# A change to a kernel

A Trainium2 kernel in Tile. Each change is traced through the code before it is run; then its result is given, and at the end why.

## The inputs

From the reference program:

~~~python
D_MODEL = 1024
BATCH = 1
SEQ = 1024
DEPTH = 1
DEC_BATCH = 1
DEC_SEQ = 2048
PAST_LEN = 128
GRID_W = 64
NA_HEADS = 8
NA_HEAD_DIM = 64
NA_WIDTH = NA_HEADS * NA_HEAD_DIM
WIN_R = 8
WIN_C = 16
Q_BLOCK_C = 16
K_BLOCK_C = 32
DN_HEADS = 4
DN_HEAD_DIM = 128
DN_WIDTH = DN_HEADS * DN_HEAD_DIM
CONV_K = 5
CHUNK = 64
N_DIR = 2
EPS = 1e-6
PROJ_SIZES = (3 * NA_WIDTH, NA_WIDTH, 3 * DN_WIDTH, DN_WIDTH, N_DIR * DN_HEADS, N_DIR * DN_HEADS, D_MODEL, D_MODEL)
D_IN = 3 * NA_WIDTH + NA_WIDTH + 3 * DN_WIDTH + DN_WIDTH + 2 * N_DIR * DN_HEADS + 2 * D_MODEL
kernel_name = "hybrid_natten_gdn_encoder"
_drawn_inputs = setup_inputs
def setup_inputs(seed: int = 0) -> dict:
    key = jax.random.key(seed)
    ks = jax.random.split(key, 14)
    nrm = jax.random.normal
    x_prompt = nrm(ks[0], (BATCH, SEQ, D_MODEL), jnp.float32)
    x_sample = nrm(ks[1], (DEC_BATCH, DEC_SEQ, D_MODEL), jnp.float32)
    norm_g = 1.0 + 0.02 * nrm(ks[2], (DEPTH, D_MODEL), jnp.float32)
    w_in = nrm(ks[3], (DEPTH, D_MODEL, D_IN), jnp.float32) * D_MODEL ** -0.5
    attn_q_norm_g = 1.0 + 0.02 * nrm(ks[4], (DEPTH, NA_HEAD_DIM), jnp.float32)
    attn_k_norm_g = 1.0 + 0.02 * nrm(ks[5], (DEPTH, NA_HEAD_DIM), jnp.float32)
    attn_rpb = 0.02 * nrm(ks[6], (DEPTH, NA_HEADS, 2 * WIN_R - 1, 2 * WIN_C - 1), jnp.float32)
    dn_conv_w = nrm(ks[7], (DEPTH, CONV_K, 3 * DN_WIDTH), jnp.float32) * CONV_K ** -0.5
    dn_a_log = jnp.log(jax.random.uniform(ks[8], (DEPTH, N_DIR, DN_HEADS), jnp.float32, minval=1.0, maxval=16.0))
    dt = jnp.exp(jax.random.uniform(ks[9], (DEPTH, N_DIR, DN_HEADS), jnp.float32,
                                    minval=math.log(1e-3), maxval=math.log(1e-1)))
    dn_dt_bias = dt + jnp.log(-jnp.expm1(-dt))
    dn_norm_g = 1.0 + 0.02 * nrm(ks[10], (DEPTH, DN_HEAD_DIM), jnp.float32)
    w_branch_a = nrm(ks[11], (DEPTH, NA_WIDTH, D_MODEL), jnp.float32) * NA_WIDTH ** -0.5
    w_branch_b = nrm(ks[12], (DEPTH, DN_WIDTH, D_MODEL), jnp.float32) * DN_WIDTH ** -0.5
    w_out = nrm(ks[13], (DEPTH, D_MODEL, D_MODEL), jnp.float32) * D_MODEL ** -0.5
    return {"x_prompt": x_prompt, "x_sample": x_sample, "norm_g": norm_g, "w_in": w_in,
            "attn_q_norm_g": attn_q_norm_g, "attn_k_norm_g": attn_k_norm_g, "attn_rpb": attn_rpb,
            "dn_conv_w": dn_conv_w, "dn_a_log": dn_a_log, "dn_dt_bias": dn_dt_bias, "dn_norm_g": dn_norm_g,
            "w_branch_a": w_branch_a, "w_branch_b": w_branch_b, "w_out": w_out}
def setup_inputs(seed=0):
    import zlib
    import numpy as np
    out = dict(_drawn_inputs(seed))
    spreads = {}
    factors = {'norm_g': 5.43,
     'attn_q_norm_g': 8.0,
     'attn_k_norm_g': 8.0,
     'attn_rpb': 112.337,
     'dn_norm_g': 23.926}
    for name, (base, spread) in spreads.items():
        noise = np.random.default_rng([zlib.crc32(name.encode()), seed]).standard_normal(out[name].shape)
        drawn = base * np.exp(spread * noise) if base else spread * noise
        out[name] = __import__('jax').numpy.asarray(drawn.astype(out[name].dtype))
    for name, factor in factors.items():
        out[name] = (out[name] * factor).astype(out[name].dtype)
    return out
~~~

## The kernel

This version passes the check below. Parts that the changes do not touch are left out, as marked.

~~~python
from contextlib import ExitStack
import numpy as np
import concourse.bass as bass
import concourse.tile as tile
from concourse import bass_isa, mybir
F32 = mybir.dt.float32
F16 = mybir.dt.float16
BF16 = mybir.dt.bfloat16
I32 = mybir.dt.int32
AF = mybir.ActivationFunctionType
ALU = mybir.AluOpType
AX = mybir.AxisListType
PSUM = bass.MemoryType.PSUM
DRAM = bass.MemoryType.DRAM
MUL, ADD, SUB, MAX, MIN = ALU.mult, ALU.add, ALU.subtract, ALU.max, ALU.min
D = 1024
EPS = 1e-6
NEG = -1e30
SEQS = (("s", 2048), ("p", 1024))
BLK = 512
NB = 6
QA, KA, VA, ZA, QB, KB, VB, ZB, BA, GA, GB = 0, 512, 1024, 1536, 2048, 2560, 3072, 3584, 4096, 4112, 5136
def constants():
    i = np.arange(128)
    c = np.zeros((128, 768), np.float32)
    c[:, 0:128] = np.eye(128)
    c[:, 128:256] = np.where(i[:, None] <= i[None, :], 0.0, NEG)
    c[:, 256:384] = np.where(i[:, None] >= i[None, :], 0.0, NEG)
    c[:, 384:512] = i[:, None] <= i[None, :]
    c[:, 512:640] = i[:, None] >= i[None, :]
    c[:, 640:768] = 1.0
    return c
class K:
    pass
def emit(nc, tc, x_prompt, x_sample, norm_g, w_in, attn_q_norm_g, attn_k_norm_g, attn_rpb, dn_conv_w, dn_a_log,
         dn_dt_bias, dn_norm_g, w_branch_a, w_branch_b, w_out, cst, y_prompt, y_sample):
    V, S, G, T, SY = nc.vector, nc.scalar, nc.gpsimd, nc.tensor, nc.sync
    win = w_in[0]
    def pool(name, bufs=1, side=None, space=None):
        kw = {}
        if space is not None:
            kw["space"] = space
        if side is not None:
            kw["side"] = side
        p = tc.tile_pool(name=name, bufs=bufs, **kw)
        return p, p.__enter__()
    def close(p):
        p.__exit__(None, None, None)
    p_dr, dr = pool("dr", space=DRAM)
    p_cp, cp = pool("cp")
    ident = cp.tile([128, 128], F32, name="ident")
    SY.dma_start(ident, cst[:, 0:128])
    pg = cp.tile([128, 1], F32, name="pg")
    def pow2(m, p, s, k, V=V):
        V.tensor_scalar_max(m, m, 1e-30)
        V.tensor_scalar(p.bitcast(I32), m.bitcast(I32), 0x7F800000, None, op0=ALU.bitwise_and)
        V.tensor_scalar(s.bitcast(I32), p.bitcast(I32), -1.0, float((254 + k) << 23), op0=MUL, op1=ADD)
    def rpow(out, in_, halves, n):
        G.tensor_tensor(out, in_, halves[:, 0:1].to_broadcast([128, n]), op=ALU.pow)
    mhalf = cp.tile([128, 1], F32, name="mhalf")
    G.memset(mhalf, -0.5)
    def wprep(wst_pool, sm, src, hi, lo, tag="xt", bufs=3):
        n = src.shape[1]
        kt = src.shape[0] // 128
        st = wst_pool.tile([128, kt, n], F32, name="wst", tag=tag, bufs=bufs)
        SY.dma_start(st, src.rearrange("(k p) c -> p k c", p=128))
        m = sm.tile([128, 1], F32, name="wm")
        V.tensor_reduce(m, st.rearrange("p k c -> p (k c)"), axis=AX.X, op=MAX, apply_absolute_value=True)
        m2 = sm.tile([128, 1], F32, name="wm2")
        G.partition_all_reduce(m2, m, 128, bass_isa.ReduceOp.max)
        ps = sm.tile([128, 2], F32, name="wps")
        p, s = ps[:, 0:1], ps[:, 1:2]
        pow2(m2, p, s, 14)
        S.activation(hi, st, AF.Identity, scale=s)
        V.scalar_tensor_tensor(lo, in0=st, scalar=s, in1=hi, op0=MUL, op1=SUB)
        return p
    def gemm(ps, whi, wlo, hh, hl, kt=8, c0=0, c1=128, t0=0, t1=512):
        for k in range(kt):
            T.matmul(ps, whi[:, k, c0:c1], hh[:, k, t0:t1], start=(k == 0), stop=False)
            T.matmul(ps, whi[:, k, c0:c1], hl[:, k, t0:t1], start=False, stop=False)
            T.matmul(ps, wlo[:, k, c0:c1], hh[:, k, t0:t1], start=False, stop=(k == kt - 1))
    HB = BLK // 2
    hdr = [dr.tile([128, 2, 2, 8, HB], F16, name=f"hdr{b}") for b in range(NB)]
    obd = [dr.tile([512, BLK], F32, name=f"obd{b}") for b in range(NB)]
    zad = [dr.tile([512, BLK], F32, name=f"zad{b}") for b in range(NB)]
    szd = [dr.tile([512, BLK], F32, name=f"szd{b}") for b in range(NB)]
    blk_src = [x_sample[0, BLK * b:BLK * b + BLK, :] for b in range(4)] + \
              [x_prompt[0, BLK * b:BLK * b + BLK, :] for b in range(2)]
    PTF = "sc"
    stk = []
    QZ, QH, QI, QW, QM = (dict(P=SY, A=S, G=G)[c] for c in "PGPPP")
    def opn(*a, **k):
        q, t = pool(*a, **k)
        stk.append(q)
        return t
    sm = opn("sm", bufs=4)
    dcp = opn("dcp")
    wdp = opn("wdp", bufs=3)
    SLOTS = 7
    slot = opn("slot", bufs=SLOTS)
    wk = opn("wk", bufs=2)
    PSB = [2, 2, 2, 1, 1]
    ps_tr = opn("ps_tr", bufs=PSB[1], space=PSUM)
    ps_sc = opn("ps_sc", bufs=PSB[2], space=PSUM)
    ZT = "z" if len(PSB) > 4 else "mm"
    LVT = "lv"
# ... lines 107 to 111 left out
    HPS = 3000
    with tc.high_priority(HPS + 200):
        gs = dcp.tile([128, 1], F32, name="gs")
        grow = slot.tile([128, D], F32, name="grow", tag="KQ")
        SY.dma_start(grow, norm_g.to_broadcast([128, D]))
        gm = sm.tile([128, 1], F32, name="gm", bufs=1)
        V.tensor_reduce(gm, grow, axis=AX.X, op=MAX, apply_absolute_value=True)
        pow2(gm, pg, gs, 0)
        V.tensor_scalar(grow, grow, gs, 512.0, op0=MUL, op1=MUL)
    mask = dcp.tile([128, 2, 128], BF16, name="mask")
    mask_ = slot.tile([128, 256], F32, name="mask_", tag="IT")
    SY.dma_start(mask_, cst[:, 128:384])
    V.tensor_copy(mask.rearrange("p a b -> p (a b)"), mask_)
    ones = dcp.tile([128, 8], F32, name="ones")
    G.memset(ones, 1.0)
    def hprep_rows(src, hh, hl, t0):
        xt = slot.tile([128, D], F32, name="xt", tag="IT")
        SY.dma_start(xt, src)
        jk = slot.tile([128, D], BF16, name="jk", tag="Vt")
        ss = sm.tile([128, 2], F32, name="ss")
# ... lines 132 to 134 left out
        G.tensor_tensor(rs, ss, mhalf, op=ALU.pow)
        V.scalar_tensor_tensor(xt, in0=xt, scalar=rs, in1=grow, op0=MUL, op1=MUL)
        for half in range(2):
            pt = ps_mm.tile([128, 4, 128], F32, name="pt", tag="mm")
            for j in range(4):
                k = 4 * half + j
                T.transpose(pt[:, j, :], xt[:, 128 * k:128 * k + 128], ident)
            S.activation(hh[:, 4 * half:4 * half + 4, t0:t0 + 128], pt, AF.Copy)
            V.tensor_tensor(hl[:, 4 * half:4 * half + 4, t0:t0 + 128], pt,
                            hh[:, 4 * half:4 * half + 4, t0:t0 + 128], op=SUB)
    cwr = wk.tile([60, 128], F32, name="cwr", tag="gr", bufs=1)
    SY.dma_start(cwr, dn_conv_w[0].rearrange("t (g p) -> (t g) p", p=128))
    cw_ps = ps_tr.tile([128, 512], F32, name="cw_ps", tag="tr")
    T.transpose(cw_ps[:, :60], cwr, ident[:60, :60])
    cw = dcp.tile([128, 60], F32, name="cw")
    V.tensor_copy(cw, cw_ps[:, :60])
    dng = dcp.tile([128, 1], F32, name="dng")
    SY.dma_start(dng, dn_norm_g[0].rearrange("(p o) -> p o", o=1))
    nal = dcp.tile([128, 8], F32, name="nal")
    SY.dma_start(nal, dn_a_log.rearrange("o d h -> o (d h)").to_broadcast([128, 8]))
    S.activation(nal, nal, AF.Exp)
    V.tensor_scalar_mul(nal, nal, -1.0)
    dtb = dcp.tile([128, 8], F32, name="dtb")
    SY.dma_start(dtb, dn_dt_bias.rearrange("o d h -> o (d h)").to_broadcast([128, 8]))
    fcol = iter(range(32))
    fall = dcp.tile([128, 32], F32, name="fall")
    def fscale(p, k=-23):
        c = next(fcol)
        f = fall[:, c:c + 1]
        V.tensor_scalar(f, p, pg, 2.0 ** k, op0=MUL, op1=MUL)
        return f
    wba = [dcp.tile([128, 8, 16], F16, name=f"wba{i}") for i in range(2)]
    fba = fscale(wprep(wk, sm, win[:, BA:BA + 16], wba[0], wba[1], tag="gr", bufs=1))
    wd, fd = {}, {}
    Q64 = dcp.tile([128, 4, 64], F32, name="Q64")
    G.memset(Q64, 0.0)
    SG = "P"
    SGH = 0
    def stage(h):
        return (wk if h > SGH or not SG else slot), sm
    def stkw(h):
        return dict(tag="xt", bufs=1) if h > SGH or not SG else dict(tag=SG, bufs=SLOTS)
    def load_w(h, pi):
        w = wdp.tile([128, 2, 8, 128], F16, name="wd")
        c = (QB, KB, VB)[pi] + 128 * h
        fd[h, pi] = fscale(wprep(*stage(h), win[:, c:c + 128], w[:, 0], w[:, 1], **stkw(h)))
        wd[h, pi] = w[:, 0], w[:, 1]
    def gemm_tok(ps, w, hh, hl, t0):
        for k in range(8):
            T.matmul(ps, hh[:, k, t0:t0 + 128], w[0][:, k, :], start=(k == 0), stop=False)
            T.matmul(ps, hh[:, k, t0:t0 + 128], w[1][:, k, :], start=False, stop=False)
            T.matmul(ps, hl[:, k, t0:t0 + 128], w[0][:, k, :], start=False, stop=(k == 7))
    ba = dcp.tile([128, 8, 16], F32, name="ba")
    tabs = []
    def raw_tables(b, hb):
        pb = ps_mm.tile([128, 4, 16], F32, name="pb", tag="mm")
        for c in range(4):
            gemm_tok(pb[:, c, :], wba, *hb[c // 2], 128 * (c % 2))
        S.activation(ba[:, 4 * (b % 2):4 * (b % 2) + 4, :], pb, AF.Identity, scale=fba)
    def tables(u):
        be, al = ba[:, :, 0:8], ba[:, :, 8:16]
        def tl(name, bufs=3):
            return wk.tile([128, 8, 8], F32, name=name, bufs=bufs)
        t = K()
        nbeta = tl("nbeta")
        S.activation(nbeta, be, AF.Tanh, scale=0.5)
        V.tensor_scalar(nbeta, nbeta, -0.5, -0.5, op0=MUL, op1=ADD)
        tmp = slot.tile([128, 8, 128], F32, name="tmp", tag="IT")
# ... lines 203 to 206 left out
        V.scalar_tensor_tensor(e, in0=xa, scalar=-1.0, in1=xa, op0=MUL, op1=MAX)
        S.activation(e, e, AF.Exp, scale=-1.0)
        V.tensor_scalar_add(z, e, 2.0)
        V.reciprocal(z, z)
        V.tensor_tensor(z, z, e, op=MUL)
        V.tensor_tensor(w, z, z, op=MUL)
# ... lines 213 to 215 left out
        V.scalar_tensor_tensor(q, in0=q, scalar=1.0, in1=z, op0=ADD, op1=MUL)
        V.tensor_scalar(q, q, 2.0, 0.0, op0=MUL, op1=ADD)
        V.scalar_tensor_tensor(q, in0=xa, scalar=0.0, in1=q, op0=MAX, op1=ADD)
        V.tensor_tensor(q, q, nal[:, None, :].to_broadcast([128, 8, 8]), op=MUL)
        pc = ps_tr.tile([128, 2, 8, 8], F32, name="pc", tag="tr")
# ... lines 221 to 230 left out
        V.tensor_tensor(nbeg, gl, gc, op=SUB)
        S.activation(nbeg, nbeg, AF.Exp)
        V.tensor_tensor(nbeg, nbeg, nbeta, op=MUL)
        pr = ps_tr.tile([128, 128], F32, name="pr", tag="tr")
        T.transpose(pr[:64, :], gc.rearrange("p a b -> p (a b)"), ident)
        gr = wk.tile([64, 128], F32, name="gr", tag="gr", bufs=1)
        V.tensor_copy(gr, pr[:64, :])
        gd = dr.tile([8, 8, 128], F32, name=f"gd{u}")
# ... lines 239 to 241 left out
    FIRST, LAST = (0, 4), (3, 5)
    raws = {}
    HPA = 0
    ACC = 2
    def project(h, b, hb):
        for pi in (1, 0, 2):
            r = wk.tile([128, BLK + 4], F32, name=f"raw{pi}")
            pp = ps_mm.tile([128, BLK], F32, name="pp", tag="mm")
# ... lines 250 to 264 left out
        S.activation(acc, rv(0), AF.Identity, scale=cw[:, g:g + 1])
        S.activation(tap, rv(1), AF.Identity, scale=cw[:, 12 + g:13 + g])
        G.tensor_tensor(acc, acc, tap, op=ADD)
# ... lines 268 to 277 left out
        S.activation(th, acc, AF.Tanh, scale=0.5)
        V.scalar_tensor_tensor(dst, in0=th, scalar=1.0, in1=acc, op0=ADD, op1=MUL)
        yield
    def operands(h, b):
        o = K()
        o.KQ = slot.tile([128, 4, 2, 128], F32, name="KQ")
        o.kh = slot.tile([128, 4, 128], F32, name="kh")
        o.V = slot.tile([128, 4, 128], F32, name="Vt")
        o.P = slot.tile([128, 2, 4, 128], F32, name="P")
        o.IT = slot.tile([128, 2, 4, 128], F32, name="IT")
        o.tb, o.bi, o.h, o.b = tabs[b // 2], b % 2, h, b
        obs[h, b] = o
        yield from side(decays(h, o), k_chain(h, b, o), q_chain(h, b, o), v_chain(h, b, o))
        yield from triangles(h, o)
    def k_chain(h, b, o):
        sk = o.P[:, 0]
        yield from conv_silu(raws[h, b, 1], 4 + h, sk, o.kh, sk)
        pt = ps_tr.tile([128, 4, 128], F32, name="ptk", tag="tr")
        for c in range(4):
            T.transpose(pt[:, c, :], sk[:, c, :], ident)
        rk = wk.tile([128, 4], F32, name="rqk", bufs=4)
# ... lines 299 to 310 left out
        pt = ps_tr.tile([128, 4, 128], F32, name="ptk2", tag="tr")
# ... lines 312 to 314 left out
    def q_chain(h, b, o):
        yield
        qv = o.KQ[:, :, 1, :]
        yield from conv_silu(raws[h, b, 0], h, o.V, qv, qv)
        rq = norms(qv, raws[h, b, 0])
        o.rq = slot.tile([128, 4], F32, name="rq", bufs=8)
        G.tensor_scalar(o.rq, rq, 128.0 ** -0.5, 1.0, op0=MUL, op1=MUL)
    def v_chain(h, b, o):
        yield
        yield
        sv = o.P[:, 1]
        yield from conv_silu(raws[h, b, 2], 8 + h, sv, o.KQ[:, :, 0, :], sv)
        pt = ps_tr.tile([128, 4, 128], F32, name="ptv", tag="tr")
        for c in range(4):
            T.transpose(pt[:, c, :], sv[:, c, :], ident)
        S.activation(o.V, pt, AF.Copy, scale=0.5)
    def norms(x, sq):
        sq = sq[:, 0:BLK].rearrange("p (c t) -> p c t", c=4)
        S.activation(sq, x, AF.Square)
        pn = ps_tr.tile([128, 4, 8], F32, name="pn", tag="tr")
        for c in range(4):
            T.matmul(pn[:, c, :], sq[:, c, :], ones, start=True, stop=True)
        r = wk.tile([128, 4], F32, name="rqk", bufs=4)
        V.tensor_scalar_add(r, pn[:, :, 0], 4 * EPS)
        rpow(r, r, mhalf, 4)
        return r
# ... lines 341 to 353 left out
    def triangles(h, o):
        tb, bi, DT = o.tb, o.bi, o.IT
        for c2 in range(2):
            gq = ps_tr.tile([128, 2, 2, 128], F32, name="gq", tag="tr")
# ... lines 358 to 370 left out
        if bi == 0:
            eds[h, o.b // 2] = dr.tile([2, 8, 4, 32, 32], F32, name=f"ed{h}{o.b // 2}")
# ... lines 373 to 377 left out
    def inverse(h, it, ob):
        ed = eds[h, it]
        rd = dr.tile([2, 8, 4, 32, 32], F32, name=f"rd{h}{it}")
        X = wk.tile([128, 1056], F32, name="X", bufs=1)
        U = wk.tile([128, 1024], F32, name="YT", bufs=1)
        W = wk.tile([128, 704], F32, name="Yo", bufs=1)
# ... lines 384 to 391 left out
        GD = U[:, 0:256].rearrange("p (b c i) -> p b c i", b=4, c=8)
        A16 = U[:, 256:512].rearrange("p (c i) -> p c i", c=16)
        tmp = U[:, 512:1024]
        Y = W[:, 0:512].rearrange("p (c i) -> p c i", c=16)
# ... lines 396 to 403 left out
        def mulsum(out, x, y, n):
            t = tmp[:, 0:n[0] * n[1] * n[2]].rearrange("p (a b c) -> p a b c", a=n[0], b=n[1])
            V.tensor_tensor(t, x, y, op=MUL)
            V.tensor_reduce(out, t, axis=AX.X, op=ADD)
# ... lines 408 to 444 left out
        RR = wk.tile([128, 2, 512], F32, name="RR", bufs=1)
# ... lines 446 to 449 left out
        for order in ((0, 0), (1, 1)), ((0, 1), (1, 0)):
            Z = wk.tile([128, 4, 32], F32, name="Z", bufs=1)
            Z2 = wk.tile([128, 4, 64], F32, name="Z2", bufs=1)
            yield from side(*(levels(ob[bi], d, (Rt, Rc)[d][:, d, 4 * bi:4 * bi + 4, :],
                                     (Rc, Rt)[d][:, d, 4 * bi:4 * bi + 4, :], Q64, Z, Z2) for bi, d in order))
    def levels(o, d, Pd, Qd, Q6, Z, Z2):
        E = o.P[:, d]
# ... lines 457 to 463 left out
        lv = ps_lv.tile([128, 4, 4, 32], F32, name="lv", tag=LVT)
# ... lines 465 to 478 left out
        A = 0 if d == 0 else 64
        B = 64 - A
# ... lines 481 to 485 left out
        lv = ps_lv.tile([128, 2, 4, 64], F32, name="lv2", tag=LVT)
# ... lines 487 to 493 left out
    def mm32(out, lhsT, rhs, r, c):
        T.matmul(out, lhsT, rhs, start=True, stop=True, tile_position=(32 * r, 32 * c))
    SS = {}
    def step(o, d, c, first_chunk, first_visit, last_chunk=False):
# ... lines 498 to 501 left out
        P, IT = o.P[:, d], o.IT[:, d]
        if first_visit:
            o.d0 = d
        M = o.P[:, o.d0, c, :]
        pk = ps_sc.tile([128, 4, 128], F32, name="pk", tag="sc")
        t = wk.tile([128, 128], F32, name="t", bufs=TBF)
# ... lines 508 to 516 left out
        if not last_chunk:
            vn2 = wk.tile([128, 128], F32, name="vn2", bufs=VNB)
            S.activation(vn2, pk[:, 0], AF.Identity, scale=col(tb.nbeg))
        vn = wk.tile([128, 128], F32, name="vn", bufs=VNB)
# ... lines 521 to 530 left out
        if first_chunk:
            SS[key] = wk.tile([128, 128], F32, name=f"S{int(key[0])}{d}", bufs=1)
# ... lines 533 to 539 left out
    def side(*gens):
        gens = list(gens)
        while gens:
            for g in list(gens):
                if next(g, g) is g:
                    gens.remove(g)
            yield
    def finish(o):
        M = o.P[:, o.d0]
        ss = sm.tile([128, 4], F32, name="ssf", bufs=2)
        for c in range(4):
            S.activation(o.P[:, 1 - o.d0, c, :], M[:, c, :], AF.Square, accum_out=ss[:, c:c + 1])
        a = sm.tile([128, 4], F32, name="af", bufs=4)
        G.tensor_tensor(a, ss, o.rq, op=MUL)
        G.tensor_tensor(a, a, o.rq, op=MUL)
        G.tensor_scalar(a, a, 1.0 / 128, EPS, op0=MUL, op1=ADD)
        rpow(a, a, mhalf, 4)
        G.tensor_tensor(a, a, o.rq, op=MUL)
# ... lines 558 to 561 left out
    def finish_late():
        for o in late:
            M = o.P[:, o.d0]
            pt = dict(sc=ps_sc, tr=ps_tr, lv=ps_lv, mm=ps_mm)[PTF].tile([128, 4, 128], F32, name="ptf", tag=PTF)
            for c in range(4):
                T.transpose(pt[:, c, :], M[:, c, :], ident)
            ot = M.rearrange("p c t -> p (c t)")
            S.activation(ot, pt.rearrange("p c t -> p (c t)"), AF.Identity, scale=dng)
            S.dma_start(obd[o.b][128 * o.h:128 * o.h + 128, :], ot)
        late.clear()
    obs = {}
    def scans(h, it):
        ob = [obs[h, 2 * it], obs[h, 2 * it + 1]]
        g = inverse(h, it, ob)
        next(g)
        yield
        next(g)
        for i, _ in enumerate(g):
            if i == FLK:
# ... lines 581 to 583 left out
        for n in range(8):
# ... lines 585 to 589 left out
            if it == 2:
                gens.append(step(obs[h, bi], 1, c, False, False, n == 7))
            yield from side(*gens)
            if n == FLN:
                finish_late()
# ... lines 595 to 600 left out
    def load_z(h, tag="wz"):
        zw = []
        for c in (ZB, ZA):
            w = wdp.tile([128, 2, 8, 128], F16, name="wz", tag=tag, bufs=2 if tag == "wz" else 3)
            hf = fscale(wprep(*stage(h), win[:, c + 128 * h:c + 128 * h + 128], w[:, 0], w[:, 1], **stkw(h)), -24)
            zw.append((w[:, 0], w[:, 1], hf))
        return zw
    def gates(h, b, hb, zw, alt=False):
        for i, ((hi, lo, hf), dst) in enumerate(zip(zw, (szd, zad))):
            if alt and i:
                pz = ps_mm.tile([128, BLK], F32, name="pz", tag="mm")
            else:
                pz = ps_z.tile([128, BLK], F32, name="pz", tag=ZT)
            for j in range(2):
                gemm(pz[:, HB * j:HB * j + HB], hi, lo, *hb[j], t1=HB)
            th = wk.tile([128, BLK], F32, name="thz", bufs=THB)
# ... lines 617 to 621 left out
    def load_h(b):
        hb = []
        for j in range(2):
            hh = hp.tile([128, 8, HB], F16, name="hh")
            hl = hp.tile([128, 8, HB], F16, name="hl")
            QH.dma_start(hh, hdr[b][:, 0, j])
            QH.dma_start(hl, hdr[b][:, 1, j])
            hb.append((hh, hl))
        return hb
    NPR = 2
    FLN = 1
    FLK = 0
    THB = 1
    VNB = 3
    TBF = 3
    ALT = 1
    ZI = 3
    FL = 2
    HPZ = 0
    ud = dr.tile([48, 120, 32], F32, name="ud")
    gg, pq, npq = (cp.tile([128, 1], F32, name=n) for n in ("gg", "pq", "npq"))
    def bias_table():
        gq2, gk2 = sm.tile([128, 1], F32, name="gq2", bufs=1), sm.tile([128, 1], F32, name="gk2", bufs=1)
        for j in range(2):
            SY.dma_start(gq2[64 * j:64 * j + 64], attn_q_norm_g[0].rearrange("(p o) -> p o", o=1))
            SY.dma_start(gk2[64 * j:64 * j + 64], attn_k_norm_g[0].rearrange("(p o) -> p o", o=1))
        V.scalar_tensor_tensor(gg, in0=gq2, scalar=0.125, in1=gk2, op0=MUL, op1=MUL)
        V.scalar_tensor_tensor(gq2, in0=gg, scalar=-1.0, in1=gg, op0=MUL, op1=MAX)
        G.partition_all_reduce(gk2, gq2, 128, bass_isa.ReduceOp.max)
        V.tensor_scalar_max(gk2, gk2, 2.0 ** -10)
        pow2(gk2, pq, gq2, 0)
        V.tensor_tensor(gg, gg, gq2, op=MUL)
        V.tensor_scalar_mul(npq, pq, -1.0)
        rp = wk.tile([120, 31], F32, name="rp", tag="gr", bufs=1)
        SY.dma_start(rp, attn_rpb[0].rearrange("h r c -> (h r) c"))
        V.tensor_scalar_mul(rp, rp, gq2[:120])
        ng = wk.tile([120, 16 * 32], F32, name="ng", tag="thz", bufs=1)
        G.memset(ng, NEG)
# ... lines 660 to 662 left out
        for ct, off in enumerate((0, -8, -16)):
            for ci in range(16):
                w0 = (max(ci - 8, 0), ci, min(8 + ci, 16))[ct]
                d0 = w0 + off - ci + 15
                SY.dma_start(ud[16 * ct + ci, :, w0:w0 + 16], rp[:, d0:d0 + 16])
                if ci % 2:
                    yield
    abp = cp.tile([128, 8], F32, name="abp")
    pab, po_, sab, so_ = (abp[:, i:i + 1] for i in range(4))
    wt0 = dr.tile([128, 6 * 1024], F16, name="wt0")
    def attn_weights():
        for j, c in enumerate((QA, KA, VA)):
            wt = slot.tile([128, 2, 8, 128], F16, name="wt", tag="KQ")
            p = wprep(slot, sm, win[:, c:c + 128], wt[:, 0], wt[:, 1], tag="P", bufs=SLOTS)
            V.tensor_copy(abp[:, 4 + j:5 + j], p)
            for a in range(2):
                SY.dma_start(wt0[:, 1024 * (3 * a + j):1024 * (3 * a + j + 1)], wt[:, a].rearrange("p k c -> p (k c)"))
            yield
    def absmax(lists):
        m1 = sm.tile([128, 2], F32, name="am1", bufs=1)
        for l, srcs in enumerate(lists):
            m = sm.tile([128, len(srcs)], F32, name="am", bufs=1)
            for i, src in enumerate(srcs):
                st = slot.tile([128, src.shape[0] // 128, src.shape[1]], F32, name="wst", tag="P")
                SY.dma_start(st, src.rearrange("(k p) c -> p k c", p=128))
                V.tensor_reduce(m[:, i:i + 1], st.rearrange("p k c -> p (k c)"), axis=AX.X, op=MAX,
                                apply_absolute_value=True)
                if i % 2:
                    yield
            V.tensor_reduce(m1[:, l:l + 1], m, axis=AX.X, op=MAX)
        m2 = sm.tile([128, 2], F32, name="am2", bufs=1)
        G.partition_all_reduce(m2, m1, 128, bass_isa.ReduceOp.max)
        pow2(m2, abp[:, 0:2], abp[:, 2:4], 14)
    def hpgen(g, off):
        while True:
            with tc.high_priority(off):
                done = next(g, 1) == 1
            if done:
                return
            yield
    def feed():
        prev = None
        for h in range(4):
# ... lines 706 to 708 left out
            for b in range(NB):
                if h:
                    hb = load_h(b)
                else:
                    hb = []
                    for j in range(2):
                        hh = hp.tile([128, 8, HB], F16, name="hh")
                        hl = hp.tile([128, 8, HB], F16, name="hl")
# ... lines 717 to 727 left out
                if h == 0:
                    raw_tables(b, hb)
                yield from project(h, b, hb)
                if b == 0 and h < ZI:
                    zw = load_z(h)
                if h < ZI:
                    yield from hpgen(gates(h, b, hb, zw), HPZ)
                if h == 0 and b % 2:
                    tables(b // 2)
                if h < 3 and b >= 3:
                    load_w(h + 1, (1, 0, 2)[b - 3])
                if prev:
                    yield from hpgen(operands(*prev), HPA)
                    if prev[1] % 2:
                        yield prev[0], prev[1] // 2
                prev = h, b
        yield from operands(*prev)
        yield 3, 2
        zw = [(h, load_z(h, "wz" if h == 3 else "wd")) for h in range(ZI, 4)]
# ... lines 747 to 749 left out
        for b in range(NB):
            hb = load_h(b)
            for h, w in zw:
                for _ in gates(h, b, hb, w, ALT):
                    for _ in range(NPR):
                        next(prep, None)
                    yield
        for _ in prep:
# ... lines 758 to 760 left out
    HPO = 2000
    def back_step():
        if HPO:
            with tc.high_priority(HPO):
                done = next(back[0], 1) == 1
        else:
            done = next(back[0], 1) == 1
        if done:
            back.pop(0)
# ... lines 770 to 782 left out
    oad = [dr.tile([512, BLK], F32, name=f"oad{b}") for b in range(NB)]
    TB = 256
    PIN, LA, LB, LC, LQ, SBB, PHB, SQB, QSB, OTB = 7, 5, 2, 1, 2, 2, 2, 5, 2, 1
    PW = [5, 4, 3]
    BTB = 3
    XB = 3
    XS = [12, 20, 28]
    EW = {0: (0, 1), 2: (2, 3)}
    EO, NE = 0, sum(len(x) for x in EW.values())
# ... lines 792 to 796 left out
    sm = opn("nsm", bufs=4)
    NPS = [2, 1, 2, 2]
# ... lines 799 to 801 left out
    p_mm, ps_mm = pool("n_mm", bufs=NPS[0], side="right", space=PSUM)
    p_Q, ps_Q = pool("n_Q", bufs=1, side="right", space=PSUM)
    def bias_tile(h, rt):
        nr = 16 if rt == 1 else 12
        bt = wk.tile([128, 3, nr * 32], F32, name="bt", tag="bt", bufs=BTB)
        G.memset(bt, NEG)
        for ri in range(8):
            if rt == 0:
                rs = max(ri - 4, 0)
                k0, dr0 = rs, rs - ri + 7
            elif rt == 1:
# ... lines 813 to 821 left out
    def pair(hp_):
        w = K()
        w.hp, w.rt, w.q, w.k, w.sq = hp_, None, {}, {}, []
        w.hi, w.lo = (nw.tile([128, 3, 8, 128], F16, name=f"w{n}", tag=f"w{n}") for n in ("hi", "lo"))
        w.vd = dr.tile([48, 64, 256], F16, name=f"vd{hp_}")
        w.p = [None] * 3
        return w
    def pair_scales(w, V):
        fs = []
        for j in range(3):
            fs.append(sm.tile([128, 1], F32, name=f"fn{j}", bufs=2))
            V.tensor_scalar(fs[j], w.p[j], pg, 2.0 ** -23, op0=MUL, op1=MUL)
        w.frow = sm.tile([128, 2, 4], F32, name="frow", bufs=2)
        for j in range(4):
            V.tensor_copy(w.frow[:, 1, j:j + 1], fs[j // 2])
        V.scalar_tensor_tensor(w.frow[:, 0, :], in0=w.frow[:, 1, :], scalar=1.0 / 64, in1=w.frow[:, 1, :], op0=MUL, op1=MUL)
        w.fo = sm.tile([128, 1], F32, name="fo", bufs=3)
        V.tensor_scalar_mul(w.fo, fs[2], 2.0 ** 20)
    def load_weights(n, src, hi, lo, done, s=None):
        def load():
            st = wk.tile([128, src.shape[0] // 128, src.shape[1]], F32, name="wst", tag="xt", bufs=XB)
            with tc.issue_after(anchors["last"].ins):
                SY.dma_start(st, src.rearrange("(k p) c -> p k c", p=128))
            if s is None:
                at(2, "dve", biggest, st)
            else:
                at(3, "act", high, st, s)
        def biggest(st):
            m, m2 = sm.tile([128, 1], F32, name="wm"), sm.tile([128, 1], F32, name="wm2")
            VP.tensor_reduce(m, st.rearrange("p k c -> p (k c)"), axis=AX.X, op=MAX, apply_absolute_value=True)
            G.partition_all_reduce(m2, m, 128, bass_isa.ReduceOp.max)
            at(1, "dve", scale, st, m2)
        def scale(st, m2):
            ps = sm.tile([128, 2], F32, name="wps", bufs=8)
            pow2(m2, ps[:, 0:1], ps[:, 1:2], 14, VP)
            done(ps[:, 0:1])
            at(1, "act", high, st, ps[:, 1:2])
        def high(st, s):
            SP.activation(hi, st, AF.Identity, scale=s)
            at(1, "dve", low, st, s)
        def low(st, s):
            VP.scalar_tensor_tensor(lo, in0=st, scalar=s, in1=hi, op0=MUL, op1=SUB)
        at(n, "dma", load)
    def next_pair(w):
        def done(j):
            def f(p):
                w.p[j] = p
                if j == 2:
                    pair_scales(w, VP)
            return f
        for j, c in enumerate((QA, KA, VA)):
            load_weights(XS[j], win[:, c + 128 * w.hp:c + 128 * w.hp + 128], w.hi[:, j], w.lo[:, j], done(j))
    class Pinned:
        def __init__(self, eng, on):
            self.eng, self.on, self.last = eng, on, None
        def __getattr__(self, name):
            f = getattr(self.eng, name)
            def call(*a, **k):
                i = f(*a, **k)
                if self.on and self.last is not None:
                    tc.add_manual_dep(i.ins, self.last.ins.name,
                                      mybir.DependencyInfo(mybir.DependencyClass.NoSync, mybir.DependencyReason.DATA),
                                      reason="order")
                self.last = i
            return call
    TP, VP, SP = Pinned(T, PIN & 1), Pinned(V, PIN & 2), Pinned(S, PIN & 4)
    def proj_mm(w, b, t):
        hh, hl = H[b]
        ts = slice(128 * t, 128 * t + 128)
        pp = ps_mm.tile([128, 384], F32, name="ppn", tag="mm")
        for k in range(8):
            TP.matmul(pp, hh[:, k, ts], w.hi[:, :, k, :], start=(k == 0), stop=False)
            yield
            TP.matmul(pp, hh[:, k, ts], w.lo[:, :, k, :], start=False, stop=False)
            yield
            TP.matmul(pp, hl[:, k, ts], w.hi[:, :, k, :], start=False, stop=(k == 7))
            yield
        at(0, "act", proj_parts, w, b, t, pp)
    def proj_parts(w, b, t, pp):
        qs = wk.tile([128, 384], F32, name="qs", bufs=QSB)
        SP.activation(qs, pp, AF.Copy)
        sq = wk.tile([128, 4, 64], F32, name="sqn", bufs=SQB)
        SP.activation(sq.rearrange("p a b -> p (a b)"), qs[:, 0:256], AF.Square)
        vt = wk.tile([128, 2, 128], F16, name="vt")
        SP.activation(vt[:, 0], qs[:, 256:384], AF.Copy, scale=2.0 ** -20)
        def norm():
            ss = sm.tile([128, 4], F32, name="ssn")
            VP.tensor_reduce(ss, sq, axis=AX.X, op=ADD)
            G.tensor_tensor(ss, ss, w.frow[:, 0, :], op=MUL)
            G.tensor_scalar(ss, ss, 1.0, EPS, op0=MUL, op1=ADD)
            rpow(ss, ss, mhalf, 4)
            G.tensor_tensor(ss, ss, w.frow[:, 1, :], op=MUL)
            VP.scalar_tensor_tensor(vt[:, 1], in0=qs[:, 256:384], scalar=2.0 ** -20, in1=vt[:, 0], op0=MUL, op1=SUB)
            r0 = row0[b] + 2 * t
            anchors[b] = anchors["last"] = SY.dma_start(w.vd[r0:r0 + 2].rearrange("r c e -> (r c) e"), vt.rearrange("p a b -> p (a b)"))
            at(1, "dve", scale, ss)
        def scale(ss):
            VP.tensor_tensor(sq, qs[:, 0:256].rearrange("p (a b) -> p a b", a=4),
                             ss[:, :, None].to_broadcast([128, 4, 64]), op=MUL)
            w.sq.append(sq.rearrange("p a b -> p (a b)"))
            if t % 2:
                at(1, "pe", proj_tr, w, b, t // 2)
        at(1, "dve", norm)
    def proj_tr(w, b, t2):
        pt = ps_Q.tile([128, 2, 256], F32, name="pqk", tag="Q")
        for j in range(2):
            x = w.sq.pop(0)
            TP.transpose(pt[:, 0].rearrange("p (b r c) -> p r b c", b=4, r=4)[:, 2 * j:2 * j + 2], x[:, 0:128], ident)
            TP.transpose(pt[:, 1, 128 * j:128 * j + 128], x[:, 128:256], ident)
        if t2 == 0:
            w.q[b] = tuple(nk.tile([128, BLK], F16, name=n, bufs=5) for n in ("qh", "ql"))
        sq = 0 if b < 4 else 1
        if sq not in w.k:
            w.k[sq] = tuple(nk.tile([128, (2048, 1024)[sq]], F16, name=f"{n}{sq}", bufs=(1, 2)[sq]) for n in ("kh", "kl"))
# ... lines 936 to 940 left out
        def high():
            SP.activation(qv(qh), pq_, AF.Identity, scale=gg)
            SP.activation(kh[:, bs], pt[:, 1], AF.Copy)
        def low():
            VP.scalar_tensor_tensor(qv(ql), in0=pq_, scalar=gg, in1=qv(qh), op0=MUL, op1=SUB)
            VP.tensor_tensor(kl[:, bs], pt[:, 1], kh[:, bs], op=SUB)
            nonlocal done
            done += 1
        at(1, "act", high)
        at(1, "dve", low)
    def unit_scores(u):
# ... lines 952 to 956 left out
        if (cb, hd) == (0, 0):
            if w.rt != rt:
                w.rt, w.bts = rt, [None, None]
            w.Os = wk.tile([128, 4, 128], F32, name="Os")
# ... lines 961 to 966 left out
        pS = ps_S.tile([128, 512], F32, name="pS", tag="S")
# ... lines 968 to 970 left out
        u.Sb = wk.tile([128, 512], F32, name="Sb", bufs=SBB)
        mx = sm.tile([128, 1], F32, name="mx")
        VP.tensor_tensor_reduce(out=u.Sb[:, 0:N], in0=pS[:, 0:N], in1=w.bts[hd][:, (0, 1, 1, 2)[cb], :], scale=1.0,
                                scalar=-3e38, op0=ADD, op1=MAX, accum_out=mx)
        u.nm = sm.tile([128, 1], F32, name="nm")
        VP.tensor_tensor(u.nm, mx, npq, op=MUL)
    def unit_exp(u):
        N = 32 * u.nr
        u.sme = sm.tile([128, 1], F32, name="sme", bufs=8)
        SP.activation(u.Sb[:, 0:N], u.Sb[:, 0:N], AF.Exp, scale=pq, bias=u.nm, accum_out=u.sme)
    def unit_transpose(u):
        w, N = u.w, 32 * u.nr
        if u.hd == 0:
            w.vw = wk.tile([128, 4, 256], F16, name="vw")
            for j in range(u.nr // 4):
                SY.dma_start(w.vw[:, j, :], w.vd[u.kr + 4 * j:u.kr + 4 * j + 4, u.kc:u.kc + 32, :])
        u.vw = w.vw
        pT = ps_T.tile([128, 512], F32, name="pT", tag="T")
        for j in range(u.nr // 4):
            TP.transpose(pT[:, 128 * j:128 * j + 128], u.Sb[:, 128 * j:128 * j + 128], ident)
        u.ph = wk.tile([128, 512], F16, name="ph", bufs=PHB)
        u.pl = wk.tile([128, 512], F16, name="pl", bufs=PHB)
        SP.activation(u.ph[:, 0:N], pT[:, 0:N], AF.Copy)
        u.pT = pT
    def unit_low(u):
        N = 32 * u.nr
        VP.tensor_tensor(u.pl[:, 0:N], u.pT[:, 0:N], u.ph[:, 0:N], op=SUB)
        u.rs = sm.tile([128, 1], F32, name="rsn")
        VP.reciprocal(u.rs, u.sme)
    def unit_values(u):
        po = ps_O.tile([128, 2, 64], F32, name="pon", tag="o")
        nch = u.nr // 4
        for j in range(nch):
            js = slice(128 * j, 128 * j + 128)
            vv = u.vw[:, j, :].rearrange("p (a h e) -> p a h e", a=2, h=2)[:, :, u.hd, :]
            TP.matmul(po, u.ph[:, js], vv, start=(j == 0), stop=False)
            TP.matmul(po[:, 0], u.pl[:, js], vv[:, 0], start=False, stop=(j == nch - 1))
        u.po = po
    def unit_out(u):
        po, hs = u.po, slice(64 * u.hd, 64 * u.hd + 64)
        SP.activation(u.Os[:, u.cb, hs], po[:, 1], AF.Identity, scale=u.rs)
        VP.scalar_tensor_tensor(u.Os[:, u.cb, hs], in0=po[:, 0], scalar=u.rs, in1=u.Os[:, u.cb, hs], op0=MUL, op1=ADD)
    def block_out(u):
        pO = ps_T.tile([128, BLK], F32, name="pO", tag="T")
        for cb in range(4):
            TP.transpose(pO.rearrange("p (r c) -> p r c", c=64)[:, :, 16 * cb:16 * cb + 16], u.Os[:, cb], ident)
        dst = lambda d: d[u.b][128 * u.w.hp:128 * u.w.hp + 128, :]
        ot = wk.tile([128, BLK], F32, name="otn", bufs=OTB)
        SY.dma_start(ot, dst(zad))
        def gate():
            VP.scalar_tensor_tensor(ot, in0=pO, scalar=u.w.fo, in1=ot, op0=MUL, op1=MUL)
            SY.dma_start(dst(oad), ot)
        at(1, "dve", gate)
    def split(src, s, hi, lo, bufs):
        kt = src.shape[0] // 128
        st = wk.tile([128, kt, src.shape[1]], F32, name="wst", tag="xt", bufs=bufs)
        SY.dma_start(st, src.rearrange("(k p) c -> p k c", p=128))
        S.activation(hi, st, AF.Identity, scale=s)
        V.scalar_tensor_tensor(lo, in0=st, scalar=s, in1=hi, op0=MUL, op1=SUB)
    def gate_tile(e):
        p = h1 if e < 3 else hr
        g = p.tile([128, 2, 2, 8, 128], F16, name=f"g{e}", tag="h", bufs=4 if e < 3 else 8)
        for j in range(2):
            wg[e, j] = g[:, j, 0], g[:, j, 1], fg[:, 2 * e + j:2 * e + j + 1]
        if e % 2 == 0:
            y = (h1 if e < 2 else hr).tile([128, 2, 2, 2, 4, 128], F16, name=f"y{e}", tag="h", bufs=4 if e < 2 else 8)
            for i in range(2):
                for j in range(2):
                    wy[e + i, j] = y[:, i, j, 0], y[:, i, j, 1]
    def gate_src(e, j):
        c = (GA, GB)[j] + 128 * e
        return win[:, c:c + 128]
    def branch_src(e, j):
        return (w_branch_a, w_branch_b)[j][0][:, 128 * e:128 * e + 128]
    def gate_scale(e, j, V):
        return lambda p: V.tensor_scalar(wg[e, j][2], p, pg, 2.0 ** -24, op0=MUL, op1=MUL)
    def last_weights(n, e):
        gate_tile(e)
        for j in range(2):
            load_weights(n + 4 * j, gate_src(e, j), wg[e, j][0], wg[e, j][1], gate_scale(e, j, VP))
            load_weights(n + 4 * j + 2, branch_src(e, j), wy[e, j][0], wy[e, j][1], None, sab)
    fg = cp.tile([128, 16], F32, name="fg")
    wg, wy = {}, {}
    H = [None] * NB
    for b in (4, 5, 0, 1, 2, 3):
        H[b] = [(h1 if b > 3 else hr).tile([128, 8, BLK], F16, name=f"r{n}{b}", tag="h", bufs=4 if b > 3 else 8)
                for n in "hl"]
    def load_H(b):
        for j in range(2):
            for i in range(2):
                SY.dma_start(H[b][i][:, :, HB * j:HB * j + HB], hdr[b][:, i, j])
# ... lines 1062 to 1068 left out
    def chunk_tiles():
        t = [nw.tile([128, 3072], F16, name=f"w{n}", tag=f"w{n}") for n in ("hi", "lo")]
        return ([x[:, 0:2048].rearrange("p (k t) -> p k t", t=TB) for x in t],
                [x[:, 2048:3072].rearrange("p (k t) -> p k t", t=TB) for x in t])
    def load_chunk(i):
        h, o = chunk_tiles()
        for n in range(2):
            SY.dma_start(h[n], hdr[i // 2][:, n, i % 2])
        return h, o
    def early():
        nonlocal ps_g, p_g
        for p in (p_Q, p_mm):
            close(p)
        p_g, ps_g = pool("p_g", bufs=3, side="right", space=PSUM)
    ps_g = p_g = first = None
    units, B, C, E, O, sn, done = [], [], [], [], [], 0, 0
    later = {}
    def at(n, eng, f, *a):
        later.setdefault((sn + n, eng), []).append((f, a))
    def run(eng):
        for f, a in later.pop((sn, eng), ()):
            f(*a)
    def work(n, mm):
        for _ in range(n):
            next(mm, None)
    def slot(mm):
        nonlocal sn
        run("dma")
        work(PW[0], mm)
        for u in O:
            unit_out(u)
            if (u.cb, u.hd) == (3, 1):
                at(0, "pe", block_out, u)
        O.clear()
        run("act")
        run("dve")
        low = None
        if B and B[0][0] <= sn:
# ... lines 1107 to 1114 left out
        work(PW[1], mm)
        run("pe")
        if units and units[0][0] <= sn:
            u = units.pop(0)[1]
# ... lines 1119 to 1154 left out
    while units or B or C or E or O or later:
        if p_g is None and done == 48:
            early()
        slot(iter(()))
    def branches(i, wk, sm, oa_, ob_, **kw):
        cs = slice(TB * (i % 2), TB * (i % 2) + TB)
        oa, ob, sz = (wk.tile([128, 4, TB], F32, name=n, **kw) for n in ("oa", "ob", "sz"))
        for t, d in ((oa, oad), (ob, obd), (sz, szd)):
            SY.dma_start(t, d[i // 2].rearrange("(k p) t -> p k t", p=128)[:, :, cs])
        G.tensor_tensor(ob, ob, sz, op=MUL)
        m = sm.tile([128, 2], F32, name="om")
        for j, t in enumerate((oa, ob)):
            V.tensor_reduce(m[:, j:j + 1], t.rearrange("p k t -> p (k t)"), axis=AX.X, op=MAX, apply_absolute_value=True)
        m1 = sm.tile([128, 1], F32, name="om1")
        V.tensor_tensor(m1, m[:, 0:1], m[:, 1:2], op=MAX)
        m2 = sm.tile([128, 1], F32, name="om2")
        G.partition_all_reduce(m2, m1, 128, bass_isa.ReduceOp.max)
        pp, sp_ = nw.tile([128, 1], F32, name="opp"), sm.tile([128, 1], F32, name="osp")
        pow2(m2, pp, sp_, 14)
        for (hi, lo), t in ((oa_, oa), (ob_, ob)):
            S.activation(hi, t, AF.Identity, scale=sp_)
            V.scalar_tensor_tensor(lo, in0=t, scalar=sp_, in1=hi, op0=MUL, op1=SUB)
        return (oa_, ob_), pp
    th0 = nw.tile([128, 6, TB], F32, name="th", tag="whi")
    for e in range(3):
        for j in range(2):
            g = ps_g.tile([128, TB], F32, name="pg_", tag="g")
            gemm(g, wg[e, j][0], wg[e, j][1], *first[0], t1=TB)
            S.activation(th0[:, 2 * e + j], g, AF.Tanh, scale=wg[e, j][2])
    ob0 = nw.tile([128, 3, 4, TB], F16, name="ob0", tag="wlo")
# ... lines 1185 to 1189 left out
    sm = opn("psm", bufs=4)
    ps_y = opn("p_y", bufs=3, space=PSUM)
    ps_o = opn("p_o", bufs=2, space=PSUM)
    XB = 4
# ... lines 1194 to 1198 left out
    woh = pw.tile([128, 8, D], F16, name="woh")
    wol = pw.tile([128, 8, D], F16, name="wol")
# ... lines 1201 to 1203 left out
    fab = pw.tile([128, 1], F32, name="fab")
    V.tensor_tensor(fab, pab, po_, op=MUL)
    V.tensor_scalar_mul(fab, fab, 2.0 ** (-1 + 26 - 42))
    srcs = [(x_sample[0], y_sample[0], TB * i) for i in range(8)] + [(x_prompt[0], y_prompt[0], TB * i) for i in range(4)]
    for i, (xs, ys, t0) in enumerate(srcs):
        (hh, hl), oa_ = load_chunk(i) if i else first
        if i:
            ob_ = [wk.tile([128, 4, TB], F16, name=f"ob{n}", bufs=1) for n in "hl"]
# ... lines 1212 to 1214 left out
        fo = sm.tile([128, 1], F32, name="ofo")
        V.tensor_tensor(fo, pp, fab, op=MUL)
        mh = wk.tile([128, 8, TB], F16, name="mh")
        ml = wk.tile([128, 8, TB], F16, name="ml")
        for e in range(8):
            us = []
            for j in range(2):
                if i == 0 and e < 3:
                    th = th0[:, 2 * e + j]
                else:
                    g = ps_g.tile([128, TB], F32, name="pg_", tag="g")
                    gemm(g, wg[e, j][0], wg[e, j][1], hh, hl, t1=TB)
                    th = wk.tile([128, TB], F32, name="gth", bufs=3)
                    S.activation(th, g, AF.Tanh, scale=wg[e, j][2])
                y = ps_y.tile([128, TB], F32, name="py_", tag="y")
# ... lines 1230 to 1235 left out
        for t in range(TB // 128):
            ts = slice(128 * t, 128 * t + 128)
            xt = wk.tile([128, D], F32, name="xo", tag="xt", bufs=XB)
            SY.dma_start(xt, xs[t0 + 128 * t:t0 + 128 * t + 128, :])
            for n in range(2):
                ns = slice(512 * n, 512 * n + 512)
                po = ps_o.tile([128, 512], F32, name="po_", tag="o")
# ... lines 1243 to 1254 left out
_INS = ["x_prompt", "x_sample", "norm_g", "w_in", "attn_q_norm_g", "attn_k_norm_g", "attn_rpb", "dn_conv_w", "dn_a_log",
        "dn_dt_bias", "dn_norm_g", "w_branch_a", "w_branch_b", "w_out"]
_OUTS = [("y_prompt", (1, 1024, 1024)), ("y_sample", (1, 2048, 1024))]
def kernel(**inputs):
    import concourse.bacc as bacc
    from concourse.bass_utils import run_bass_kernel_spmd
    nc = bacc.Bacc("TRN2", target_bir_lowering=False, num_devices=1)
    arrays = {f"in_{n}": np.ascontiguousarray(inputs[n]) for n in _INS}
    arrays["in_cst"] = constants()
    aps = {n[3:]: nc.dram_tensor(n, a.shape, mybir.dt.from_np(a.dtype), kind="ExternalInput").ap()
           for n, a in arrays.items()}
    for n, shape in _OUTS:
        aps[n] = nc.dram_tensor(f"out_{n}", shape, F32, kind="ExternalOutput").ap()
# ... lines 1268 to 1272 left out
~~~

## The check

Each version is built for the chip and then run in the instruction-level simulator with its race detector on. The run must end, and the outputs must be finite and agree with the reference within bounds. A version can fail by a data race, a semaphore race, a deadlock, NaN or inf, wrong values, a read of memory that it has not written, or a refusal by the build. The simulator fills memory that was never written with NaN and refuses most reads of bytes that still belong to an earlier tile. Tile gives a tile its slot at its first write; tiles of one tag take their slots in the order in which the code first writes them, while other ready work may be reordered; a deadlock over slots is found when the kernel is built.

## Change 1, to the kernel above

~~~diff
--- before.py
+++ after.py
@@ -2,7 +2,7 @@
 import numpy as np
 import concourse.bass as bass
 import concourse.tile as tile
-from concourse import bass_isa, mybir
+from concourse import mybir
 F32 = mybir.dt.float32
 F16 = mybir.dt.float16
 BF16 = mybir.dt.bfloat16
@@ -59,6 +59,13 @@
         G.tensor_tensor(out, in_, halves[:, 0:1].to_broadcast([128, n]), op=ALU.pow)
     mhalf = cp.tile([128, 1], F32, name="mhalf")
     G.memset(mhalf, -0.5)
+    def allmax(sm, m2, m):
+        d = dr.tile([1, 128], F32, name=f"mx{next(mxs)}")
+        SY.dma_start(d.rearrange("n p -> p n"), m)
+        b = sm.tile([128, 128], F32, name="mb", bufs=2)
+        SY.dma_start(b, d.to_broadcast([128, 128]))
+        V.tensor_reduce(m2, b, axis=AX.X, op=MAX)
+    mxs = iter(range(1000))
     def wprep(wst_pool, sm, src, hi, lo, tag="xt", bufs=3):
         n = src.shape[1]
         kt = src.shape[0] // 128
@@ -67,7 +74,7 @@
         m = sm.tile([128, 1], F32, name="wm")
         V.tensor_reduce(m, st.rearrange("p k c -> p (k c)"), axis=AX.X, op=MAX, apply_absolute_value=True)
         m2 = sm.tile([128, 1], F32, name="wm2")
-        G.partition_all_reduce(m2, m, 128, bass_isa.ReduceOp.max)
+        allmax(sm, m2, m)
         ps = sm.tile([128, 2], F32, name="wps")
         p, s = ps[:, 0:1], ps[:, 1:2]
         pow2(m2, p, s, 14)
@@ -647,7 +654,7 @@
             SY.dma_start(gk2[64 * j:64 * j + 64], attn_k_norm_g[0].rearrange("(p o) -> p o", o=1))
         V.scalar_tensor_tensor(gg, in0=gq2, scalar=0.125, in1=gk2, op0=MUL, op1=MUL)
         V.scalar_tensor_tensor(gq2, in0=gg, scalar=-1.0, in1=gg, op0=MUL, op1=MAX)
-        G.partition_all_reduce(gk2, gq2, 128, bass_isa.ReduceOp.max)
+        allmax(sm, gk2, gq2)
         V.tensor_scalar_max(gk2, gk2, 2.0 ** -10)
         pow2(gk2, pq, gq2, 0)
         V.tensor_tensor(gg, gg, gq2, op=MUL)
@@ -691,7 +698,8 @@
                     yield
             V.tensor_reduce(m1[:, l:l + 1], m, axis=AX.X, op=MAX)
         m2 = sm.tile([128, 2], F32, name="am2", bufs=1)
-        G.partition_all_reduce(m2, m1, 128, bass_isa.ReduceOp.max)
+        for l in range(2):
+            allmax(sm, m2[:, l:l + 1], m1[:, l:l + 1])
         pow2(m2, abp[:, 0:2], abp[:, 2:4], 14)
     def hpgen(g, off):
         while True:
@@ -847,11 +855,16 @@
             else:
                 at(3, "act", high, st, s)
         def biggest(st):
-            m, m2 = sm.tile([128, 1], F32, name="wm"), sm.tile([128, 1], F32, name="wm2")
+            m = sm.tile([128, 1], F32, name="wm")
             VP.tensor_reduce(m, st.rearrange("p k c -> p (k c)"), axis=AX.X, op=MAX, apply_absolute_value=True)
-            G.partition_all_reduce(m2, m, 128, bass_isa.ReduceOp.max)
-            at(1, "dve", scale, st, m2)
-        def scale(st, m2):
+            at(1, "pe", spread, st, m)
+        def spread(st, m):
+            pm = ps_Q.tile([128, 128], F32, name="pm", tag="Q")
+            TP.transpose(pm, m.to_broadcast([128, 128]), ident)
+            at(1, "dve", scale, st, pm)
+        def scale(st, pm):
+            m2 = sm.tile([128, 1], F32, name="wm2")
+            VP.tensor_reduce(m2, pm, axis=AX.X, op=MAX)
             ps = sm.tile([128, 2], F32, name="wps", bufs=8)
             pow2(m2, ps[:, 0:1], ps[:, 1:2], 14, VP)
             done(ps[:, 0:1])
@@ -1168,7 +1181,7 @@
         m1 = sm.tile([128, 1], F32, name="om1")
         V.tensor_tensor(m1, m[:, 0:1], m[:, 1:2], op=MAX)
         m2 = sm.tile([128, 1], F32, name="om2")
-        G.partition_all_reduce(m2, m1, 128, bass_isa.ReduceOp.max)
+        allmax(sm, m2, m1)
         pp, sp_ = nw.tile([128, 1], F32, name="opp"), sm.tile([128, 1], F32, name="osp")
         pow2(m2, pp, sp_, 14)
         for (hi, lo), t in ((oa_, oa), (ob_, ob)):
~~~

### Trace

1. The hunks in order.
   - The `bass_isa` import goes.
   - `allmax` is new: a DRAM tile `mx{n}` [1,128], an SBUF tile `mb` [128,128] F32 (512 bytes per partition, `bufs=2`), two SP DMAs and a VectorE max.
   - `wprep`, `bias_table`, `absmax` (two columns) and `branches` call it.
   - In `load_weights`, `biggest` now queues `spread` on "pe" one slot later. `spread` takes a PSUM tile `pm` under tag "Q" of `ps_Q` and transposes `m`. `scale` then reduces `pm` on VectorE one slot after that.

2. Is any use of `bass_isa` left? The five printed uses (`wprep`, `bias_table`, `absmax`, `biggest`, `branches`) are all replaced. Unprinted lines cannot be checked.

3. `allmax`: who writes the bytes before they are read? `SY.dma_start(d.rearrange("n p -> p n"), m)` writes all 128 floats, and the broadcast load reads the same 128. Both DMAs are on SP. The Trainium skill's DMA page says that two DMAs through one queue are not ordered and that the dependent one needs the first's completion semaphore. `d` is a pool tile, so the dependency is tracked and the wait is generated. `mxs` is bound before the first call of `allmax`, and each tile has its own name. Closed.

4. Shapes and values in `allmax`. Each partition of `b` holds all 128 maxima, so the reduction over X gives the global maximum everywhere. In `absmax`, `m2[:, l:l+1]` is written for l = 0 and 1 before `pow2` reads both. In `bias_table`, `gk2` is overwritten after its last read in `gg`, and `gq2` is read by the store before `pow2` rewrites it; both are tracked. `branches` passes its own `sm`. At most 1 KiB is added per pool that calls it, so growth is small.

5. Is `TP.transpose(pm, m.to_broadcast([128, 128]), ident)` legal and right? `in_[p, j] = m[p]`, so `out[i, j] = m[j]`: every row of `pm` holds all the maxima. The output is 512 bytes in one bank, fp32 to fp32. VectorE reads one PSUM input, which is allowed. The partition dim of the operand steps normally and the free step is 0. The values hold.

6. Does the PSUM slot of tag "Q" suffice? `p_Q, ps_Q = pool("n_Q", bufs=1, ...)` has one buffer. `pqk` [128,2,256] fills 2048 bytes, one bank, and `pm` fits the same slot. No space is added, but two kinds of tile now take turns in one slot. Whichever is first written second waits until the readers of the other are done.

7. Where are those readers emitted? `proj_tr` runs under "pe" in slot k and queues `at(1, "act", high)` and `at(1, "dve", low)`, so the readers of `pqk` come in slot k+1. `spread` in slot k queues `at(1, "dve", scale, ...)`, so the reader of `pm` also comes in slot k+1. If the two writers fall in different slots, the earlier tile's readers are emitted before the later writer, because `slot` runs "act" and "dve" ahead of `run("pe")`. That case closes.

8. Can both fall in one slot? `PW = [5, 4, 3]` gives 12 generator steps per slot if the third entry is worked like the other two (those lines are left out). `proj_mm` has 24 yields, so one `t` takes two slots. For a pair whose matmuls start at slot s0, the 25th step runs `at(0, "act", proj_parts, ...)` at s0+2. For t = 1 it runs at s0+4, norm at s0+5, scale at s0+6 and `proj_tr` at s0+7. Two further `t` later it is s0+11, then s0+15, s0+19, s0+23 and so on: every slot congruent to 3 mod 4.

9. The weight loads: `XS = [12, 20, 28]`. `load` runs at base+12, `biggest` at base+14 and `spread` at base+15. The others come at base+23 and base+31. All are congruent to 3 mod 4 from the base. If `next_pair` is called at the start of a pair (base = s0), every one of the three meets a `proj_tr` in the same "pe" list. The call of `next_pair` is left out, so the base is not certain; a base off by one to three slots would avoid it.

10. What happens in such a slot k? `PIN = 7`, so `TP`, `VP` and `SP` are all pinned: each instruction has an order edge to the one before it on its engine.
   - Suppose `proj_tr` runs first. The transpose into `pm` waits for `pqk` to be released, which needs `low`'s two VectorE reads in slot k+1.
   - After `run("pe")` in slot k comes `if units and units[0][0] <= sn:`, which pops a unit. The name `unit_scores` and the printed `VP.tensor_tensor_reduce(... in0=pS ...)` show a PE matmul into `pS` followed by a VectorE read of it.
   - That PE matmul is pinned behind the `pm` transpose. The VectorE read of `pS` is pinned ahead of `low`.
   - So `pm` waits for `low`, `low` waits for the `pS` read, the read waits for the `pS` matmul, and the matmul waits for `pm`. The cycle is closed.

11. Does the opposite order escape? With `spread` first, `pqk` waits for `scale`'s `VP.tensor_reduce(m2, pm, ...)` in slot k+1. That is pinned behind the same `pS` read, whose matmul is pinned behind the `pqk` transposes. The cycle is the same. Only a slot without a unit would escape: a pair has 6·4·2 = 48 units and 6·8 = 48 slots, so about one unit goes in each slot once the pipeline has filled.

12. Does the old code have this exposure? `G.partition_all_reduce` was not pinned and took no PSUM slot, so `proj_tr` was the only user of tag "Q", four slots apart.

13. A second place: `early()` closes `p_Q` once `done == 48`, while `last_weights` also reaches `spread` through `load_weights(..., None)` sources. Whether a `spread` comes after the close depends on the left-out calls (`EW`), so this is only possible.

14. Weighing. `allmax` and the values of the transpose hold. The single "Q" slot shared by two writers in one software slot, under pinned queues, makes a wait cycle. The printed offsets agree mod 4 for the natural base, and the build would meet this cycle before anything is run. The use of `ps_Q` after closing ranks behind it. The forecast is a deadlock over the slot; the doubt left is the unseen call position of `next_pair`.

Verdict before the run: it deadlocks (chance of passing: 30 in 100).

### Result

The version deadlocked.

~~~text
DeadlockException: Deadlock detected!
Tile bt_19141 (needed by I-19142, InstMemset from kernel.py::815) is waiting for a slot of tag 'bt' (without tag= or offset=, a tile's tag is its name) of pool 'nwk' (bufs=3); all of that tag's slots are held by bt_17985, bt_18028, bt_19081.
Tile vw_18289 (needed by I-18290, InstDMACopy from kernel.py::999) is waiting for a slot of tag 'vw' (without tag= or offset=, a tile's tag is its name) of pool 'nwk' (bufs=2); all of that tag's slots are held by vw_18063, vw_18184.
Tile pqk_18085 (needed by I-18086, InstMatmult from kernel.py::893) is waiting for a slot of tag 'Q' of pool 'n_Q' (bufs=1); all of that tag's slots are held by pm_18083.
Tile otn_19277 (needed by I-19278, InstDMACopy from kernel.py::1032) is waiting for a slot of tag 'otn' (without tag= or offset=, a tile's tag is its name) of pool 'nwk' (bufs=1); all of that tag's slots are held by otn_18565.
If the tiles on a line above must be live at the same time, raise bufs= for their tag or give some of them another tag.
  line 1281, in kernel: with tile.TileContext(nc) as tc:
~~~

## Trying a fix

Step 11 found it: `pqk_18085`, needed by I-18086, waits for the one `Q` slot (`bufs=1`) of `n_Q`, held by `pm_18083`; the other lines follow. This repair emits the reader of `pm` before `proj_tr` writes. `biggest` is queued earlier than projection `scale`, so `spread` precedes `proj_tr`.

~~~diff
--- before.py
+++ after.py
@@ -860,10 +860,11 @@
             at(1, "pe", spread, st, m)
         def spread(st, m):
-            pm = ps_Q.tile([128, 128], F32, name="pm", tag="Q")
+            pq_pool, pq_tag = (ps_Q, "Q") if p_g is None else (ps_g, "g")
+            pm = pq_pool.tile([128, 128], F32, name="pm", tag=pq_tag)
             TP.transpose(pm, m.to_broadcast([128, 128]), ident)
-            at(1, "dve", scale, st, pm)
-        def scale(st, pm):
             m2 = sm.tile([128, 1], F32, name="wm2")
             VP.tensor_reduce(m2, pm, axis=AX.X, op=MAX)
+            at(1, "dve", scale, st, m2)
+        def scale(st, m2):
             ps = sm.tile([128, 2], F32, name="wps", bufs=8)
             pow2(m2, ps[:, 0:1], ps[:, 1:2], 14, VP)
~~~

The pinned VectorE read of `pm` now comes before any `pqk` of the same software slot, and earlier `pqk` readers come before `run("pe")`, so the cycle closes at no base. After `early()` the tile comes from the open `p_g` pool, which mends the exposure of step 13. What remains is SBUF space, the `allmax` paths that the deadlock hid, and left-out users of `p_g`. A pass is likely. Chance of passing: 80 in 100.

The patched version passed the check.

The run confirms that the build orders the patched version and that the outputs hold, though not on a chip. The patch cures the fault; it gives up the one-slot gap between the `pm` transpose and its pinned VectorE read. The switch to `ps_g` was not tested alone and rests on left-out calls, so the forecast's "mends the exposure of step 13" is not proven. "the other lines follow" is only likely.

## Why change 1 failed

The rule that decides is that a tile takes its slot at its first write, and waits there until the earlier tile of a full tag is released. The section on the check says when a tile takes its slot and when such a deadlock is found. In pinned queues, no reader of the earlier tile may therefore stand behind an instruction that itself waits for the later tile's first write. Before the change, `proj_tr` alone wrote tag "Q", every fourth slot, and "act" and "dve" ran ahead of the next "pe".

On a chip. The build stops while the instructions are being ordered, so no program exists and nothing reaches a chip.

The trace in hindsight. Steps 8 to 11 decided it, and the collision offsets of steps 8 and 9 recount. Of the two orders, the run shows the one of step 11, `spread` first. Step 13 is false in "through `load_weights(..., None)` sources": there `None` is `done` for `branch_src`, called with `sab`, and those go to `high`; the `gate_src` loads reach `spread`. The patched version takes the `p_g` pool once `early()` has run, so its pass does not settle the closed-pool doubt. It does settle, for the check, those on `allmax` and the broadcast transpose. Step 8 (third entry of `PW`), step 9 (call of `next_pair`) and step 10 (matmul into `pS`) rested on left-out lines. The report names the two `Q` tiles but not the `pS` link, so that link remains inferred.

To carry over. When a change adds a second writer to a one-buffer PSUM tag in a software pipeline with pinned queues, compute the slot of each writer and of its last reader, and check that no reader of the first tile is pinned behind work that waits for the second tile's first write. Tracing those readers before that write, as the patch does, is one way to ensure it.
